# A change to a kernel

A Trainium2 kernel in raw Bass. Each change is traced through the code before it is run; then its result is given, and at the end why.

## The inputs

From the reference program:

~~~python
D_MODEL = 1024
BATCH = 1
SEQ = 512
DEPTH = 2
DEC_BATCH = 8
DEC_SEQ = 4
PAST_LEN = 1024
PAGE_SIZE = 128
N_AB_LAYERS = (DEPTH + 1) // 2
N_C_LAYERS = DEPTH // 2
N_HEADS_A = 8
HEAD_DIM_A = 64
ATTN_W = N_HEADS_A * HEAD_DIM_A
MOBA_BLOCK = 256
MOBA_TOPK = 3
Q_CHUNK = 32
CONV_CH = D_MODEL // 2
CONV_W = 3
IN_AB = 3 * ATTN_W + 3 * CONV_CH
CHUNK_C = 128
N_GROUPS_C = 8
C_WIDTH = D_MODEL
C_GROUP = C_WIDTH // N_GROUPS_C
D_FF = 4 * D_MODEL
EPS = 1e-6
kernel_name = "moba_shortconv_gmlp_hybrid_step"
_drawn_inputs = setup_inputs
def setup_inputs(seed: int = 0) -> dict:
    key = jax.random.key(seed)
    ks = jax.random.split(key, 24)
    n_pages = PAST_LEN // PAGE_SIZE
    n_used = DEC_BATCH * n_pages
    n_pool = n_used + n_used // 4
    page_table = jax.random.permutation(ks[0], n_pool)[:n_used].reshape(DEC_BATCH, n_pages).astype(jnp.int32)
    def nrm(k, shape, scale=1.0):
        return jax.random.normal(k, shape, jnp.float32) * scale
    return {
        "x_prompt": nrm(ks[1], (BATCH, SEQ, D_MODEL)),
        "x_sample": nrm(ks[2], (DEC_BATCH, DEC_SEQ, D_MODEL)),
        "cache_k": nrm(ks[3], (N_AB_LAYERS, n_pool, PAGE_SIZE, N_HEADS_A, HEAD_DIM_A)),
        "cache_v": nrm(ks[4], (N_AB_LAYERS, n_pool, PAGE_SIZE, N_HEADS_A, HEAD_DIM_A)),
        "state_conv": nrm(ks[5], (N_AB_LAYERS, DEC_BATCH, CONV_W - 1, CONV_CH)),
        "page_table": page_table,
        "c_prompt": nrm(ks[6], (BATCH, D_MODEL)),
        "c_sample": nrm(ks[7], (DEC_BATCH, D_MODEL)),
        "norm_g": 1.0 + nrm(ks[8], (DEPTH, 2, D_MODEL), 0.02),
        "w_ada": nrm(ks[9], (DEPTH, D_MODEL, 6 * D_MODEL), D_MODEL ** -0.5),
        "b_ada": nrm(ks[10], (DEPTH, 6 * D_MODEL), 0.02),
        "w_in_ab": nrm(ks[11], (N_AB_LAYERS, D_MODEL, IN_AB), D_MODEL ** -0.5),
        "conv_w": nrm(ks[12], (N_AB_LAYERS, CONV_W, CONV_CH), CONV_W ** -0.5),
        "w_out_ab": nrm(ks[13], (N_AB_LAYERS, ATTN_W + CONV_CH, D_MODEL), (ATTN_W + CONV_CH) ** -0.5),
        "w_in_c": nrm(ks[14], (N_C_LAYERS, D_MODEL, 2 * C_WIDTH), D_MODEL ** -0.5),
        "g_v": 1.0 + nrm(ks[15], (N_C_LAYERS, C_WIDTH), 0.02),
        "w_s": nrm(ks[16], (N_C_LAYERS, N_GROUPS_C, CHUNK_C, CHUNK_C), CHUNK_C ** -0.5),
        "b_s": 1.0 + nrm(ks[17], (N_C_LAYERS, N_GROUPS_C, CHUNK_C), 0.02),
        "w_out_c": nrm(ks[18], (N_C_LAYERS, C_WIDTH, D_MODEL), C_WIDTH ** -0.5),
        "w_ff1": nrm(ks[19], (DEPTH, D_MODEL, D_FF), D_MODEL ** -0.5),
        "w_ff2": nrm(ks[20], (DEPTH, D_FF, D_MODEL), D_FF ** -0.5),
        "g_final": 1.0 + nrm(ks[21], (D_MODEL,), 0.02),
    }
def setup_inputs(seed=0):
    import zlib
    import numpy as np
    out = dict(_drawn_inputs(seed))
    spreads = {}
    factors = {'g_v': 2.883, 'b_s': 7.503, 'g_final': 2.733}
    for name, (base, spread) in spreads.items():
        noise = np.random.default_rng([zlib.crc32(name.encode()), seed]).standard_normal(out[name].shape)
        drawn = base * np.exp(spread * noise) if base else spread * noise
        out[name] = __import__('jax').numpy.asarray(drawn.astype(out[name].dtype))
    for name, factor in factors.items():
        out[name] = (out[name] * factor).astype(out[name].dtype)
    return out
~~~

## The kernel

This version passes the check below. Parts that the changes do not touch are left out, as marked.

~~~python
import concourse.bass as bass
from concourse import mybir
from contextlib import ExitStack
import numpy as np
D = 1024
KC = D // 128
NH, HD = 8, 64
SEQ = 512
NB, NT = 8, 4
PAGE, NPAGES = 128, 8
PAST = PAGE * NPAGES
POOL_PAGES = 80
NTOK = SEQ + NB * NT
# ... lines 14 to 22 left out
def trunk_kernel(nc, a, out):
# ... lines 24 to 62 left out
    ab = place("ab", [128, 24, NTOK])
# ... lines 64 to 72 left out
    x_tok = place("x_tok", [128, 4, D], at=B0)
# ... lines 74 to 82 left out
    dist = place("dist", [128, 512])
    head_mask = place("head_mask", [128, 512])
    own_bias = place("own_bias", [128, 16])
    slopes = place("slopes", [128, NH])
    pages_ix = place("pages_ix", [1, 128], i32)
    ident = place("ident", [128, 128])
    ones = place("ones", [128, 128])
    rank4 = place("rank4", [128, 4])
    rep4 = place("rep4", [4, 32])
    blk_mask = place("blk_mask", [32, 32])
    tri = place("tri", [128, 128])
# ... lines 94 to 101 left out
    adaT = place("adaT", [128, 96, 9])
    amod = place("amod", [128, KC, 9])
    eps_t = place("eps", [128, 1])
    past_off = place("past_off", [128, 4])
    slope_row = place("slope_row", [128, 1])
# ... lines 107 to 116 left out
    hf = place("hf", [128, 2, NTOK], at=S0 + 4352)
    lnt = place("lnt", [128, NTOK], at=S0 + 8704)
    rstd = place("rstd", [128, NTOK], at=S0 + 10880)
    uu = place("uu", [128, 2, NTOK], at=S0 + 13056)
# ... lines 121 to 146 left out
    sm = place("sm", [128, 2, 32], at=S0 + 26176)
    s_own = place("s_own", [128, 2, 16], at=S0 + 26432)
    k_row = place("k_row", [128, 256], at=S0 + 27968)
# ... lines 150 to 163 left out
    with ctx:
# ... lines 165 to 167 left out
        AP, TP = XA[:, 0, :], XA[:, 1, :]
        def sem(name):
            return ctx.enter_context(nc.semaphore(name))
        raw_in = [sem("raw_in0"), sem("raw_in1")]
        hi_done, lo_done = sem("hi_done"), sem("lo_done")
        unit_done = sem("unit_done")
        psum_free = sem("psum_free")
        res_tmp, relu_r, relu_hi, hid_rdy = sem("res_tmp"), sem("relu_r"), sem("relu_hi"), sem("hid_rdy")
        up_t, up_ff, v_t, gt_t = sem("up_scaled"), sem("up_squared"), sem("v_scaled"), sem("gate_scaled")
# ... lines 177 to 183 stand in the diff
        half_pe, half_cp, half_T = sem("half_pe"), sem("half_copied"), sem("half_T")
        APPLY = ("u", "sm", "hf")
        EARLY = ("y", "yh", "yl", "sh", "sl")
        NORM_KEYS = [("mod", "st", "rs", "hi", "h") + APPLY]
        NORM_KEYS += [("mod", "sq", "acc", "st", "rs") + k for k in (APPLY + EARLY, EARLY, APPLY + EARLY)]
        norm = [{k: sem(f"norm{n}_{k}") for k in keys} for n, keys in enumerate(NORM_KEYS)]
        fin = {k: sem(f"fin_{k}") for k in ("zero", "g", "tp", "cp", "gm", "sq", "rs", "y")}
        out_done = sem("out_done")
        y_out = sem("y_out")
        tma_pe, tma_ev = sem("tma_pe"), sem("tma_ev")
        tmb_pe, tmb_ev = sem("tmb_pe"), sem("tmb_ev")
        st_in, gm_in, ws_in = sem("st_in"), sem("gm_in"), sem("ws_in")
        pg_in = [sem(f"pg_in{i}") for i in range(8)]
        vq_in = [sem("vq_in0"), sem("vq_in1"), sem("vq_in2")]
        page_free, v_used = sem("page_free"), sem("v_used")
        q_rdy, kt_act, kt_dve, s_pe = sem("q_rdy"), sem("kt_act"), sem("kt_dve"), sem("s_pe")
        sd = [sem("s_dve0"), sem("s_dve1")]
        s_exp, p_pe, p_act, o_pe, o2_pe = sem("s_exp"), sem("p_pe"), sem("p_act"), sem("o_pe"), sem("o2_pe")
        own_pe, own_sb = sem("own_pe"), sem("own_sb")
        a_s, a_max, a_nrm, a_exp, a_tp, a_ev, a_ev2, a_o, a_out, mix_hi, mix_rdy = (sem(n) for n in (
# ... lines 204 to 208 left out
        cv, cv_pe, cv_ev = sem("conv_pool"), sem("conv_pe"), sem("conv_ev")
        w_pe, w_dve, v_pe, v_act, v_dve, g_pe, g_s, g_hi, g_lo = (sem(n) for n in (
# ... lines 211 to 221 left out
        SHIFT = [0, 24, 48, 72]
        BANKS = [G[0][:, 0:512], G[0][:, 512:1024], G[1][:, 0:512], G[1][:, 512:1024]]
        def bt(ap):
            return ap.rearrange("p (b t) -> p b t", t=NT)
        def per_row(rows):
            return rows.unsqueeze(2).broadcast_to([128, NB, NT])
# ... lines 228 to 233 left out
        VB = [XA[:, :, :], ST[:, :, :]]
# ... lines 235 to 253 left out
            return v_third[:, b, :] if v_part(m) == 2 else kv_ring[:, 4 * v_part(m) + b, :]
        def v_before(m):
            return m - 1 if m < 3 else m - 3
# ... lines 257 to 263 stand in the diff
                ada_w[:, 0, :], ada_w[:, 1, :]]
        ADA1_IN = [(ada0_in[0], 48), (ada0_in[1], 48), (ada0_in[2], 48), (ada0_in[3], 48), (ada_in[0], 16), (ada_in[1], 16),
                   (ada0_in[2], 64), (ada0_in[3], 64)]
# ... lines 267 to 279 left out
        W_RAW = {"b1": (0, (0, 0)), "b21": (3, (1, 0)), "t4": (6, (1, 1))}
        W_SUMS = {"t12": (1, 2, 3), "t3b22": (4, 0, 4)}
# ... lines 282 to 289 left out
        def mix_src(c):
            return ab[:, c, :] if c < 4 else ab[:, 8 + c, :]
        block = ctx.enter_context(nc.Block())
        @block.sync
        def _(sp):
            sp.dma_start(c_rows[0:1, :], a["c_prompt"]).then_inc(c_in, 16)
# ... lines 296 to 302 stand in the diff
            sp.dma_start(vec_rows2[:, :], a["conv_w"].rearrange("l w (c n) -> (l w c) n", n=128)).then_inc(vec_in, 16)
            def load_panel(p, slot, src, wait=True):
                if wait:
                    sp.wait_ge(lo_done, 2 * p - 2)
                sp.dma_start(raw[:, slot, :, :], src).then_inc(raw_in[slot], 16)
            def two_panels(p, view, col, rows=None):
# ... lines 309 to 322 stand in the diff
            def k_index(g, quarter):
                m0 = 64 * g + 8 * quarter
                _, page = nc.values_load_multi_w_load_instructions(pages_ix[0:1, m0:m0 + 8], engines=(mybir.EngineType.SP,),
                                                                   min_val=0, max_val=POOL_PAGES - 1)
                return page
            def k_pages(g, quarter, page=None):
                pos = k_pos(g, 8 * quarter)
                page = k_index(g, quarter) if page is None else page
                for i in range(8):
                    sp.wait_ge(page_free, pos + i + 1)
                    sp.dma_start(kv_ring[:, (pos + i) % 8, :],
# ... lines 334 to 344 stand in the diff
            ab_panel(5)
            k_pages(0, 3)
            ab_panel(6)
            k_pages(1, 0)
            k_pages(1, 1)
            ab_panel(7)
            k_pages(1, 2)
            k_pages(1, 3)
            ab_panel(8)
            ab_panel(9)
            ab_panel(10)
            ab_panel(11)
            two_panels(12, panel["out_ab"], 0)
            two_panels(14, panel["out_ab"], 512)
            def load_ff(layer, p0):
                for b in range(4):
                    with sp.Fori(0, 2) as i:
                        two_panels(p0 + 8 * b + 2 * i, ff1_v[layer], 1024 * b + 512 * i)
                    with sp.Fori(0, 2) as i:
                        two_panels(p0 + 8 * b + 4 + 2 * i, ff2_v[layer], 512 * i, rows=KC * b)
            load_ff(0, T_FF0 // 2)
            for part, col in ((0, D), (4, 0)):
                with sp.Fori(0, 2) as i:
                    two_panels(T_C // 2 + part + 2 * i, panel["in_c"], col + 512 * i)
            with sp.Fori(0, 2) as i:
# ... lines 370 to 373 left out
            for tt in range(4):
                sp.wait_ge(fin["y"], tt + 1)
                sp.dma_start(out["y_prompt"][0, 128 * tt:128 * tt + 128, :], y_all[:, tt, :]).then_inc(y_out, 16)
            sp.wait_ge(fin["y"], 5)
            sp.dma_start(out["y_sample"].rearrange("b t n -> (b t) n"), y_all[0:32, 4, :]).then_inc(y_out, 16)
            sp.wait_ge(y_out, 80)
            sp.wait_ge(out_done, 16 * N_STORES)
        @block.gpsimd
        def _(pool):
# ... lines 383 to 386 left out
            def load_ada(c, slot, src):
                pool.wait_ge(ada_used, c - 1)
                pool.dma_start(ada_w[:, slot, :], src).then_inc(ada_in[slot], 16)
            ada_half = a["w_ada"][0].rearrange("(k p) (h n) -> p k h n", p=128, n=1024)
            ada_v = [a["w_ada"][l].rearrange("(k p) (g n) -> g p k n", p=128, n=2048) for l in range(2)]
            def add_squares(s, m):
                pool.wait_ge(s["sq"], m + 1)
                if m > 1:
                    pool.wait_ge(s["acc"], m - 1)
                nc.gpsimd.tensor_tensor(ssq[:, :], ssq[:, :], sq[:, m % 2, :], ALU.add).then_inc(s["acc"], 1)
            def norm_apply(nn, chunks=range(KC)):
# ... lines 398 to 403 stand in the diff
                    if nn == 0 and c >= 2:
                        pool.wait_ge(s["h"], c - 1)
                        pool.wait_ge(s["hi"], c - 1)
                    dst = hf[:, c % 2, SEQ:] if nn == 0 else h_all[:, c, SEQ:]
                    nc.gpsimd.tensor_tensor(bt(dst), bt(uu[:, c % 2, SEQ:]),
                                            per_row(amod[:, c, 1:9]), ALU.mult).then_inc(s["sm"], 1)
# ... lines 410 to 416 stand in the diff
                    pool.dma_start(ADA0[half][k].rearrange("p (s n) -> p s n", s=2),
                                   ada_col[:, k, 0:2, half, :]).then_inc(ada0_in[4 * half + k // 2], 16)
            def load_first(k):
# ... lines 420 to 437 left out
            def v_pages(m):
                m0 = 64 * (m // 8) + 32 + 4 * (m % 8)
                _, page = nc.values_load_multi_w_load_instructions(pages_ix[0:1, m0:m0 + 4], engines=(mybir.EngineType.Pool,),
# ... lines 441 to 445 left out
                for i in range(4):
                    if m in (3, 4):
# ... lines 448 to 454 stand in the diff
            pool.dma_start(st_rows[:, :], a["state_conv"][0].rearrange("b r n -> (b r) n")).then_inc(st_in, 16)
            for m in range(5, 8):
# ... lines 457 to 480 left out
            for ch in range(4):
# ... lines 482 to 486 left out
                did(nc.gpsimd.tensor_tensor(u_pad[:, 2:], ab[:, 16 + ch, 0:SEQ], ab[:, 20 + ch, 0:SEQ], ALU.mult))
# ... lines 488 to 490 left out
                for i in range(3):
                    dst = acc_cv if i == 0 else t_cv
# ... lines 493 to 495 left out
                    if i:
                        dst = acc_cv[:, :] if i == 1 else ab[:, 16 + ch, :]
# ... lines 498 to 549 left out
        def _(act):
            A = nc.scalar.activation
            def split_hi(u):
                q, s = u
                act.wait_ge(raw_in[(s // 2) % 2], 16 * q + 16)
                if not (isinstance(q, int) and 4 * q + s < 4):
                    act.wait_ge(unit_done, UD0 + 4 * q + s - 3)
                A(w_hi[:, s, :, :], raw[:, (s // 2) % 2, :, 128 * (s % 2):128 * (s % 2) + 128], ACT.Copy).then_inc(hi_done, 1)
# ... lines 558 to 563 left out
            def copy_out(t, slot, dst, idx):
                act.wait_ge(unit_done, UD0 + t + 1)
                A(dst[:, ds(idx, 1), :], gall[slot].unsqueeze(1), ACT.Copy).then_inc(psum_free, 1)
            def relu_at(n, which):
                return 8 * (n // 12 + 1) + 2 * n + which
            def form_hi(n, name):
                t = PAIR_T[n]
                p = t // 2
                k, src = W_RAW[name] if name in W_RAW else W_SUMS[name][:2]
# ... lines 573 to 580 left out
                if name in W_RAW:
                    act.wait_ge(raw_in[p % 2], 16 * (p // 2 + 1))
                    A(w_part(w_hi, k), w_quarter(raw, p, *src), ACT.Copy).then_inc(done, 1)
                else:
                    act.wait_ge(ws_add, WS_ADD0 + 4 * n + W_SUMS[name][2])
                    A(w_hi[:, slot, :, :], w_sum[:, src:src + 2, :, :].rearrange("p a k n -> p (a k) n"), ACT.Copy).then_inc(done, 1)
            def forms_even_hi(layer, i):
                Q, s = 4 * layer + i, norm[1 + 2 * layer]
                act.wait_ge(s["hf"], 2 * i + 1)
                act.wait_ge(s["sm"], 4 * i + 2)
# ... lines 591 to 593 left out
            def forms_odd_hi(layer, i):
# ... lines 595 to 602 left out
                act.wait_ge(s["hf"], 2 * i + 2)
                act.wait_ge(s["sm"], 4 * i + 4)
# ... lines 605 to 667 left out
            def ada_copy(g, dst=ada_sb):
                act.wait_ge(ada_used, 8 * g + 8)
                act.wait_ge(ada_tp, g)
                A(dst[:, :], AP[:, :], ACT.Copy).then_inc(ada_copied, 1)
# ... lines 672 to 678 left out
            def norm_rstd(s, dst=rstd):
# ... lines 680 to 682 left out
                A(dst[:, :], lnt[:, :], ACT.Exp, scale=-0.5).then_inc(s["rs"], 1)
            def y_hi(s, c):
                act.wait_ge(s["y"], 2 * c + 2)
                A(hn[:, c, 0, 0:NTOK], uu[:, c % 2, :], ACT.Copy).then_inc(s["yh"], 1)
            def shift_hi(nn, T, groups):
# ... lines 688 to 690 left out
                A(hn[:, :, 0, NTOK + NROW:NTOK + NROW + 1], adaT[:, SHIFT[nn]:SHIFT[nn] + KC, 0:1],
                  ACT.Copy).then_inc(norm[nn]["sh"], 1)
# ... lines 693 to 710 left out
            def early_relu(q, s, j, m, n, between=None):
                t = 4 * q + s
                split_hi(ahead(q, s))
# ... lines 714 to 716 left out
                A(rel[:, s % 2, 0:SEQ], t_up[:, s % 2, 0:SEQ], ACT.Relu, bias=b_col[:, s % 2, 0:1])
                A(rel[:, s % 2, SEQ:], t_up[:, s % 2, SEQ:], ACT.Relu).then_inc(relu_r, 1)
                act.wait_ge(relu_r, j + 1)
                A(hid[:, ds(m, 1), 0, :], rel[:, s % 2, :].unsqueeze(1), ACT.Square).then_inc(relu_hi, 1)
            def scaled_chunk(nn, c):
                s = norm[nn]
                act.wait_ge(s["u"], c + 1)
                A(h_all[:, c, 0:SEQ], uu[:, c % 2, 0:SEQ], ACT.Identity,
                  bias=adaT[:, SHIFT[nn] + c, 0:1], scale=amod[:, c, 0:1]).then_inc(s["hf"], 1)
            def apply_chunk(nn, c):
                s = norm[nn]
                sh = SHIFT[nn]
# ... lines 729 to 733 left out
                A(hf[:, c % 2, 0:SEQ], uu[:, c % 2, 0:SEQ], ACT.Identity,
                  bias=adaT[:, sh + c, 0:1], scale=amod[:, c, 0:1]).then_inc(s["hf"], 1)
                act.wait_ge(s["hf"], c + 1)
                act.wait_ge(s["sm"], 2 * c + 2)
                A(hn[:, c, 0, 0:NTOK], hf[:, c % 2, :], ACT.Copy).then_inc(s["hi"], 1)
            act.preload_act_table_set("natural_log_exp_and_others")
            act.wait_ge(pe_rows, 1)
# ... lines 741 to 748 stand in the diff
                A(x_junk[0:m, :], src, ACT.Square, accum_out=x_ss[0:m, 0, tt:tt + 1]).then_inc(x_sq, 1)
            act.wait_ge(x_sq, 5)
# ... lines 751 to 753 left out
            act.wait_ge(norm[0]["st"], 1)
            A(rstd[:, 0:SEQ], ST[:, 0, :], ACT.Copy).then_inc(norm[0]["rs"], 1)
            A(rstd[:, SEQ:], ST[:, 1, 0:32], ACT.Copy).then_inc(norm[0]["rs"], 1)
            act.wait_ge(half_pe, 1)
            A(ada_sb[:, 0:256], AP[:, 0:256], ACT.Copy).then_inc(half_cp, 1)
            split_hi((0, 0))
            split_hi((0, 1))
            for c in range(4):
                apply_chunk(0, c)
            act.wait_ge(ada_used, 8)
            A(ada_sb[:, 256:512], AP[:, 256:512], ACT.Copy).then_inc(ada_copied, 1)
# ... lines 765 to 771 stand in the diff
            def idx_of(t):
                return t if t < 12 else (t + 4 if t < 20 else t - 8)
            def k_even(g, n):
# ... lines 775 to 779 left out
            def exp_sample(g):
                act.wait_ge(sd[g], SD_EXP)
                A(s_sb[:, :], s_sb[:, :], ACT.Exp, bias=sm[:, g, 9:10], scale=SCALE, accum_out=sm[:, g, 10:11]).then_inc(s_exp, 1)
# ... lines 783 to 788 left out
            for t in range(4, 12):
                g, quarter = (t - 4) // 4, t % 4
                split_hi(ahead(t // 4, t % 4))
# ... lines 792 to 799 left out
                copy_out(t, 0, ab, t)
                if t == 6:
                    ada_copy(1, ada_sb1)
            split_hi(ahead(3, 0))
            for i in range(4):
                act.wait_ge(tma_pe, i + 1)
                dst = v_own if i < 2 else k_own
                A(dst[:, i % 2, :], TP[0:16, :], ACT.Copy).then_inc(tma_ev, 1)
# ... lines 808 to 820 left out
            for i in range(8):
                act.wait_ge(tmb_pe, i + 1)
                dst = k_tok if i < 4 else v_tok
                A(dst[:, i % 4, :], TMB[i], ACT.Copy).then_inc(tmb_ev, 1)
# ... lines 825 to 853 left out
            for p in range(NH // 2):
# ... lines 855 to 870 left out
                A(ab[:, p, 0:SEQ], OUTB, ACT.Copy).then_inc(a_out, 1)
# ... lines 872 to 885 left out
            def token_chunk(c, ps):
# ... lines 887 to 895 left out
                for tt in TILES[ps]:
                    m = 128 if tt < 4 else 32
                    src = VB[c % 2][:, 0, 128 * (tt % 2):128 * (tt % 2) + 128] if tt < 4 else VB[c % 2][0:32, 1, 0:128]
# ... lines 899 to 983 left out
        def _(dve):
            V = nc.vector
            def split_lo(u):
                q, s = u
                dve.wait_ge(hi_done, 4 * q + s + 1)
                V.tensor_tensor(w_lo[:, s, :, :], raw[:, (s // 2) % 2, :, 128 * (s % 2):128 * (s % 2) + 128],
                                w_hi[:, s, :, :].bitcast(f32), ALU.subtract).then_inc(lo_done, 1)
# ... lines 991 to 994 left out
            def step_resid(q, s, r, m, gate, last=False, between=None):
# ... lines 996 to 1002 left out
                V.tensor_tensor(bt(rtmp[:, :]), bt(gs[s % 2]),
                                per_row(adaT[:, ds(gate + m, 1), 1:9].rearrange("p a r -> p (a r)")), ALU.mult).then_inc(res_tmp, 1)
                xp = x[:, ds(m, 1), 0:SEQ].rearrange("p a n -> p (a n)")
                V.scalar_tensor_tensor(xp, gp[s % 2], adaT[:, ds(gate + m, 1), 0:1].rearrange("p a r -> p (a r)"), xp,
                                       ALU.mult, ALU.add).then_inc(res_tmp, 1)
                dve.wait_ge(res_tmp, 2 * r + 1)
                xs = x[:, ds(m, 1), SEQ:].rearrange("p a n -> p (a n)")
                V.tensor_tensor(xs, xs, rtmp[:, :], ALU.add).then_inc(psum_free, 1)
# ... lines 1011 to 1019 left out
            def norm_mod(nn, groups):
# ... lines 1021 to 1023 left out
                V.scalar_tensor_tensor(amod[:, :, :], adaT[:, base + 8:base + 16, :], 1.0,
                                       vec[:, 96 + 8 * nn:104 + 8 * nn].unsqueeze(2).broadcast_to([128, KC, 9]),
                                       ALU.add, ALU.mult).then_inc(s["mod"], 1)
                dve.wait_ge(s["mod"], 1)
            def front(nn, c):
                s = norm[nn]
                if c >= 2:
                    dve.wait_ge(s["hf"], c - 1)
                    dve.wait_ge(s["sm"], 2 * c - 3)
                V.tensor_tensor(uu[:, c % 2, :], x[:, c, :], rstd[:, :], ALU.mult).then_inc(s["u"], 1)
# ... lines 1034 to 1048 left out
            def y_front(nn, c, t):
# ... lines 1050 to 1053 left out
                V.tensor_scalar(uu[:, c % 2, 0:SEQ], x[:, c, 0:SEQ], amod[:, c, 0:1], None, ALU.mult).then_inc(s["y"], 1)
                V.tensor_tensor(bt(uu[:, c % 2, SEQ:]), bt(x[:, c, SEQ:]), per_row(amod[:, c, 1:9]), ALU.mult).then_inc(s["y"], 1)
# ... lines 1056 to 1060 left out
            def resid_and_y(T, nn, groups, r0, gate):
# ... lines 1062 to 1071 left out
                for m in range(KC):
                    t = T + m
                    def between():
# ... lines 1075 to 1079 left out
                        if nn == 2 and m == 4:
                            dve.wait_ge(w_pe, 1)
                            for half in range(2):
                                V.tensor_tensor(ws_T[:, 4 * half:4 * half + 4, :],
                                                XA[:, half, :].rearrange("p (g t) -> p g t", g=4),
                                                tri[:, :].unsqueeze(1).broadcast_to([128, 4, 128]), ALU.mult).then_inc(w_dve, 1)
# ... lines 1086 to 1088 left out
            def early_relu(q, s, j, jn, m, n):
# ... lines 1090 to 1097 left out
                V.tensor_tensor(bt(t_up[:, s % 2, SEQ:]), bt(t_up[:, s % 2, SEQ:]), per_row(b_col[:, s % 2, 1:9]),
                                ALU.add).then_inc(up_t, 1)
# ... lines 1100 to 1111 left out
            V.tensor_scalar(c_exp[:, :, :], c_exp[:, :, :], 1.0, None, ALU.add).then_inc(dve_c, 1)
# ... lines 1113 to 1117 left out
            for c in range(KC):
                dve.wait_ge(pe_x, c + 1)
                V.tensor_copy(x[:, c, :], G[c % 2][:, 0:NTOK]).then_inc(x_cp, 1)
                if c == 4:
                    dve.wait_ge(c_in, 48)
# ... lines 1123 to 1128 left out
            def half_turn(half):
                dve.wait_ge(half_pe, 2) if half == 0 else dve.wait_ge(ada_tp, 1)
                for m in range(2):
                    for part in range(2):
                        base = 8 * part + 4 * half
                        ins = V.tensor_tensor(
                            adaT[:, base:base + 4, :].rearrange("p (j m) r -> p j m r", m=2)[:, :, m, :],
# ... lines 1136 to 1138 left out
                            ALU.add)
# ... lines 1140 to 1142 left out
                V.scalar_tensor_tensor(amod[:, c0:c0 + 4, :], adaT[:, 8 + c0:12 + c0, :], 1.0,
                                       vec[:, 96 + c0:100 + c0].unsqueeze(2).broadcast_to([128, 4, 9]),
                                       ALU.add, ALU.mult).then_inc(norm[0]["mod"], 1)
                dve.wait_ge(norm[0]["mod"], half + 1)
# ... lines 1147 to 1152 stand in the diff
            split_lo((0, 1))
            for c in range(1, 4):
                front(0, c + 1)
                back(0, c)
            front(0, 5)
            half_turn(1)
            for c in range(4, KC):
                if 5 < c + 1 < KC:
# ... lines 1161 to 1168 stand in the diff
                dve.wait_ge(q_rdy, 1)
                for g in range(2):
                    for hh in range(2):
                        rows = slice(64 * hh, 64 * hh + 64)
                        qd = q_bd[rows, g, :, :].rearrange("p r (b h t) -> p r b h t", b=4, h=8)
                        for pr in range(4):
                            ins = V.tensor_scalar(qd[:, pr, :, 2 * pr + hh, :],
                                                  ab[rows, pr, SEQ + 16 * g:SEQ + 16 * g + 16].rearrange("p (b t) -> p b t", t=NT),
# ... lines 1177 to 1184 left out
            def k_odd(g, m):
                dve.wait_ge(page_free, 8 + k_pos(g, m) + 1)
                if m % 8 == 1 and (g or m > 1):
                    dve.wait_ge(s_pe, 4 * g + m // 8)
                b, pg = m // 2 % 4, m % 2
# ... lines 1190 to 1195 stand in the diff
                did(g, V.tensor_reduce(sm[:, g, 2 * i:2 * i + 2], ST[:, i, :].rearrange("p (b n) -> p b n", b=2), AX.X, ALU.add))
                did(g, V.scalar_tensor_tensor(s_sb[:, 512 * i:512 * i + 512].rearrange("p (b n) -> p b n", b=2),
                                              k_row[:, :].unsqueeze(1).broadcast_to([128, 2, 256]), slope_row[:, 0:1],
                                              ST[:, i, :].rearrange("p (b n) -> p b n", b=2), ALU.mult, ALU.add))
            def lowest_block(g):
# ... lines 1201 to 1204 left out
                did(g, V.tensor_reduce(sm[:, g, 4:5], sm[:, g, 0:4], AX.X, ALU.min))
                after(g)
            def block_bias(g):
                did(g, V.scalar_tensor_tensor(sm[:, g, 12:16], sm[:, g, 0:4], sm[:, g, 4:5], rank4[:, :], ALU.is_le, ALU.mult))
                after(g)
                did(g, V.tensor_reduce(sm[:, g, 5:6], sm[:, g, 12:16], AX.X, ALU.max))
                after(g)
                did(g, V.tensor_scalar(sm[:, g, 16:20], sm[:, g, 12:16], sm[:, g, 5:6], NEG, ALU.is_equal, ALU.mult))
                after(g)
                did(g, V.tensor_tensor(sm[:, g, 20:24], sm[:, g, 16:20], past_off[:, :], ALU.add))
                after(g)
                did(g, V.tensor_reduce(sm[:, g, 28:29], s_sb[:, PAST:], AX.X, ALU.max))
            def block_maxima(g):
                for blk in range(4):
                    cols = s_sb[:, 256 * blk:256 * blk + 256]
                    did(g, V.tensor_tensor_reduce(out=cols, in0=cols, in1=sm[:, g, 20 + blk:21 + blk].broadcast_to([128, 256]),
                                                  scale=1.0, scalar=-3e38, op0=ALU.add, op1=ALU.max,
                                                  accum_out=sm[:, g, 24 + blk:25 + blk]))
                after(g)
                did(g, V.tensor_reduce(sm[:, g, 8:9], sm[:, g, 24:29], AX.X, ALU.max))
                after(g)
                did(g, V.tensor_scalar(sm[:, g, 9:10], sm[:, g, 8:9], -SCALE, None, ALU.mult))
# ... lines 1227 to 1240 left out
            def place_o(g):
                dve.wait_ge(o2_pe, g + 1)
                for hh in range(2):
                    rows = slice(64 * hh, 64 * hh + 64)
                    src = TP[rows, 0:128].rearrange("p (b h t) -> p b h t", b=4, h=8)
# ... lines 1246 to 1249 left out
            for t in range(4, 12):
                g, quarter = (t - 4) // 4, t % 4
                step_copy(t // 4, t % 4)
                for k in range(4):
# ... lines 1254 to 1260 left out
                    if t == 8 and k == 0:
                        dve.wait_ge(own_pe, 1)
                        V.tensor_tensor(s_own[:, 0, :], AP[:, 0:16], own_bias[:, :], ALU.add).then_inc(own_sb, 1)
                        V.tensor_tensor(s_own[:, 1, :], AP[:, 16:32], own_bias[:, :], ALU.add).then_inc(own_sb, 1)
# ... lines 1265 to 1285 left out
            def maxima(h):
# ... lines 1287 to 1289 left out
                V.tensor_scalar(dist_h[:, :], dist[:, :], slopes[:, h:h + 1], None, ALU.mult).then_inc(a_max, 1)
# ... lines 1291 to 1295 left out
                for i in (1, 0, 2, 3):
                    w = 128 * (i + 1)
                    V.tensor_tensor_reduce(
                        out=P[:, hp, QOFF[i]:QOFF[i] + w], in0=SCB[hp][i], in1=dist_h[:, 384 - 128 * i:512],
                        scale=1.0, scalar=-3e38, op0=ALU.add, op1=ALU.max, accum_out=pm[:, hp, i:i + 1]).then_inc(a_max, 1)
# ... lines 1301 to 1351 left out
            def form_lo(n, name):
                t = PAIR_T[n]
                p = t // 2
                k, src = W_RAW[name] if name in W_RAW else W_SUMS[name][:2]
# ... lines 1356 to 1368 left out
            def weight_sums(n, first=True, last=True):
                t = PAIR_T[n]
                p = t // 2
                if first:
                    dve.wait_ge(raw_in[p % 2], 16 * (p // 2 + 1))
                    if n:
                        dve.wait_ge(lo_form, LO_FORM0 + 3 * n)
                        dve.wait_ge(lo_done, PAIR_T[n - 1] + 1)
                    flat = raw[:, p % 2, :, :].rearrange("p (k o) (m n) -> p o m k n", o=2, m=2)
                    V.tensor_tensor(w_sum[:, 0, :, :], flat[:, 0, 0, :, :], flat[:, 0, 1, :, :], ALU.add).then_inc(ws_add, 1)
# ... lines 1379 to 1460 left out
            def part_resid(t, ps, m, r, gate):
# ... lines 1462 to 1468 left out
                if ps == 0:
                    V.scalar_tensor_tensor(xp, rows, adaT[:, gate + m, 0:1], xp, ALU.mult, ALU.add).then_inc(psum_free, 1)
# ... lines 1471 to 1473 left out
                V.scalar_tensor_tensor(xp, rows[:, 0:256], adaT[:, gate + m, 0:1], xp, ALU.mult, ALU.add).then_inc(res_tmp, 1)
                dve.wait_ge(res_tmp, 2 * r + 1)
                V.tensor_tensor(x[:, m, SEQ:], x[:, m, SEQ:], rtmp[:, :], ALU.add).then_inc(psum_free, 1)
# ... lines 1477 to 1484 left out
            def last_sum(ps):
                t0, t1 = TILES[ps][0], TILES[ps][-1] + 1
                dve.wait_ge(fin["sq"], KC * ps + KC)
                V.tensor_reduce(fin_r[:, 0, t0:t1], fin_ss[:, :, t0:t1].rearrange("p c t -> p t c"), AX.X,
                                ALU.add).then_inc(fin["rs"], 1)
# ... lines 1490 to 1495 left out
            def ff(layer, T0, R0):
# ... lines 1497 to 1500 left out
                dve.wait_ge(norm[nn]["rs"], 2)
# ... lines 1502 to 1507 left out
                def down(b):
                    n = 4 * fast_ix(layer, b + 1)
                    for s in range(8):
                        t = T0 + 16 * b + 8 + s
                        def between():
# ... lines 1513 to 1523 left out
                            if s == 4:
                                dve.wait_ge(norm[nn]["hf"], KC)
                                dve.wait_ge(norm[nn]["sm"], 2 * KC)
# ... lines 1527 to 1553 left out
            dve.wait_ge(norm[2]["rs"], 2)
# ... lines 1555 to 1575 left out
            def v_norm(tt):
                m = 128 if tt < 4 else 32
                dve.wait_ge(v_act, 3 * tt + 3)
                dst = vn[:, tt, :] if tt < 4 else vns[:, :]
                V.scalar_tensor_tensor(dst, VB[tt % 2][0:m, :, :].rearrange("p a n -> p (a n)"), vst[0:m, 2, tt:tt + 1],
                                       gv_row[0:m, :], ALU.mult, ALU.mult).then_inc(v_dve, 1)
            def gate(g):
                dve.wait_ge(g_pe, g + 1)
                V.tensor_tensor(gate_s[:, g % 2, 0:SEQ].rearrange("p (a n) -> p a n", n=128),
                                VB[g % 2][:, 0, :].rearrange("p (a n) -> p a n", n=128),
                                bs_row[:, g, :].unsqueeze(1).broadcast_to([128, 4, 128]), ALU.add).then_inc(g_s, 1)
                V.tensor_tensor(bt(gate_s[:, g % 2, SEQ:]), bt(VB[g % 2][:, 1, 0:32]),
                                bs_row[:, g, 0:NT].unsqueeze(1).broadcast_to([128, NB, NT]), ALU.add).then_inc(g_s, 1)
# ... lines 1589 to 1594 left out
            for m in range(8):
# ... lines 1596 to 1606 left out
                V.tensor_tensor(bt(gated[:, SEQ:]), bt(gated[:, SEQ:]), per_row(b_col[:, m % 2, 1:9]), ALU.add).then_inc(gt_t, 1)
                V.scalar_tensor_tensor(gated[:, 0:SEQ], gated[:, 0:SEQ], b_col[:, m % 2, 0:1], gate_s[:, m % 2, 0:SEQ],
                                       ALU.add, ALU.mult).then_inc(gt_t, 1)
                dve.wait_ge(gt_t, 5 * m + 4)
                V.tensor_tensor(gated[:, SEQ:], gated[:, SEQ:], gate_s[:, m % 2, SEQ:], ALU.mult).then_inc(gt_t, 1)
# ... lines 1612 to 1620 left out
        def _(pe):
# ... lines 1622 to 1634 left out
            def unit(q, s, rhs, wait_k=None, slot=None, korder=range(KC), rows=0):
                t = 4 * q + s
                pe.wait_ge(lo_done, t + 1)
                if slot is None:
                    pe.wait_ge(psum_free, t + 1)
                for n, k in enumerate(korder):
                    if wait_k:
                        wait_k(n)
                    if n == 0 and slot is not None:
                        pe.wait_ge(psum_free, t + 2)
# ... lines 1645 to 1655 stand in the diff
                if k == 0:
                    pe.wait_ge(ada_copied, g)
                for j in range(4):
# ... lines 1659 to 1661 left out
            def ada_turn(g, src=ada_sb):
                pe.wait_ge(ada_copied, g + 1)
                pe.wait_ge(ada_T, g)
                for m in range(4):
                    ins = tr(TP[:, 128 * m:128 * m + 128], src[:, 128 * m:128 * m + 128], ident[:, :])
                ins.then_inc(ada_tp, 1)
            def early_unit(T, nn):
                s = norm[nn]
# ... lines 1670 to 1689 left out
            pe.wait_ge(c_in, 48)
# ... lines 1691 to 1710 left out
                             ada_sb[:, 256 * half + 128 * m:256 * half + 128 * m + 128], ident[:, :])
                ins.then_inc(ada_tp if half else half_pe, 1)
            pe.wait_ge(dve_init, 4)
# ... lines 1714 to 1720 stand in the diff
                for tt in range(4):
                    tr(G[c % 2][:, 128 * tt:128 * tt + 128], x_tok[:, tt, 128 * c:128 * c + 128], ident[:, :])
                tr(G[c % 2][:, 512:544], xs_tok[:, 128 * c:128 * c + 128], ident[0:32, 0:32]).then_inc(pe_x, 1)
            pe.wait_ge(vec_in, 48)
# ... lines 1725 to 1728 left out
            for tt in range(4):
                mm(ST[:, 0, 128 * tt:128 * tt + 128], ones[:, :], x_diag[:, tt, :], start=True, stop=True)
# ... lines 1731 to 1740 stand in the diff
                    half_products(1)
                if n == 3:
# ... lines 1743 to 1746 left out
                pe.wait_ge(norm[0]["h"], n + 1)
# ... lines 1748 to 2085 left out
            def v_turn(tt):
# ... lines 2087 to 2091 left out
                for ch in range(KC):
                    m = 128 if tt < 4 else 32
                    src = tok(v_T, ch, tt) if tt < 4 else v_T[:, ch, SEQ:]
# ... lines 2095 to 2170 left out
~~~

## The check

Each version is built for the chip and then run in the instruction-level simulator with its race detector on. The run must end, and the outputs must be finite and agree with the reference within bounds. A version can fail by a data race, a semaphore race, a deadlock, NaN or inf, wrong values, a read of memory that it has not written, or a refusal by the build. The simulator fills memory that was never written with NaN and refuses most reads of bytes that still belong to an earlier tile. The race detector takes semaphore waits and drains, with what follows from them, as order. Queue order serves between TensorE's matmuls and transposes, except in the row-tile case below; on another engine it does not order a compute instruction's write after an earlier compute instruction's read, whatever the distance. It also counts as data races, when nothing orders them, two engines on one PSUM bank and 32-partition quadrant, reads included; two matmuls from different row tiles of one tiling mode into one bank and quadrant; and two Pool instructions in which different Q7 cores both read or both write the same 16 partitions, the cores being counted from each operand's start partition. A wait on an engine's compute instruction covers its earlier compute instructions. Most reads of SBUF or PSUM bytes last written under another tensor's name are refused, padding included.

## Change 1, to the kernel above

~~~diff
--- before.py
+++ after.py
@@ -177,7 +177,8 @@
         ada0_in = [sem(f"ada0_in{k}") for k in range(KC)]
         ada_in = [sem("ada_in0"), sem("ada_in1")]
         ada_used, ada_copied, ada_tp, ada_T = sem("ada_used"), sem("ada_copied"), sem("ada_tp"), sem("ada_T")
-        c_in, vec_in, const_in, x_in = sem("c_in"), sem("vec_in"), sem("const_in"), sem("x_in")
+        c_in, vec_in, const_in, x_in, x_head, ix_in = (sem(n) for n in (
+            "c_in", "vec_in", "const_in", "x_in", "x_head", "ix_in"))
         pe_rows, act_c, dve_c, dve_init = (sem("pe_rows"), sem("act_c"), sem("dve_c"),
                                                         sem("dve_init"))
         pe_x, x_cp, x_sq, x_dg = sem("pe_x"), sem("x_cp"), sem("x_squares"), sem("x_diag")
@@ -257,7 +258,7 @@
         VQ_COUNT = [sum(v_part(i) == v_part(m) for i in range(m + 1)) for m in range(16)]
         CV_STEPS = 14
         N_STORES = 2 + 2 + 4 + 4 + 2 + 1
-        N_CONST = 12
+        N_CONST = 11
         ADA0 = [[ada_1[:, k, :] for k in range(KC)], [ada_2a[:, k, :] for k in range(4)] + [ada_2b[:, k, :] for k in range(4)]]
         KV_OUT = 4
         ADA1 = [ada_e[0][:, :], ada_e[1][:, :], ada_w[:, 0, :], ada_w[:, 1, :], ada_v0[0][:, :], ada_v0[1][:, :],
@@ -296,7 +297,7 @@
             sp.dma_start(c_rows[1:9, :], a["c_sample"]).then_inc(c_in, 16)
             sp.dma_start(ident[:, :], a["k_ident"]).then_inc(c_in, 16)
             for tt in range(4):
-                sp.dma_start(x_tok[:, tt, :], a["x_prompt"][0, 128 * tt:128 * tt + 128, :]).then_inc(x_in, 16)
+                sp.dma_start(x_tok[:, tt, :], a["x_prompt"][0, 128 * tt:128 * tt + 128, :]).then_inc(x_head if tt < 2 else x_in, 16)
             sp.dma_start(xs_tok[:, :], a["x_sample"].rearrange("b t n -> (b t) n")).then_inc(x_in, 16)
             sp.dma_start(vec_rows[0:96, :], a["b_ada"].rearrange("l (c n) -> (l c) n", n=128)).then_inc(vec_in, 16)
             sp.dma_start(vec_rows[96:128, :], a["norm_g"].rearrange("l s (c n) -> (l s c) n", n=128)).then_inc(vec_in, 16)
@@ -309,14 +310,16 @@
                 for s in range(2):
                     src = view[:, :, ds(col + 256 * s, 256)] if rows is None else view[:, ds(rows, KC), ds(col + 256 * s, 256)]
                     load_panel(p + s, s, src)
+            sp.wait_ge(x_head, 32)
             load_panel(0, 0, panel["in_ab"][:, :, 0:256], wait=False)
+            sp.dma_start(pages_ix[:, :], a["page_order"]).then_inc(ix_in, 16)
             sp.wait_ge(ada0_in[5], 32)
             load_panel(1, 1, panel["in_ab"][:, :, 256:512], wait=False)
-            for dst, src in ((dist, "k_dist"), (head_mask, "k_head_mask"), (own_bias, "k_own_bias"), (slopes, "k_slopes"),
-                             (rank4, "k_rank4"), (k_row, "k_row"), (past_off, "k_past_off"),
-                             (slope_row, "k_slope_row"), (rep4, "k_rep4"), (blk_mask, "k_blk_mask"), (tri, "k_tri"),
-                             (pages_ix, "page_order")):
-                sp.dma_start(dst[:, :], a[src]).then_inc(const_in, 16)
+            def load_consts():
+                for dst, src in ((dist, "k_dist"), (head_mask, "k_head_mask"), (own_bias, "k_own_bias"), (slopes, "k_slopes"),
+                                 (rank4, "k_rank4"), (k_row, "k_row"), (past_off, "k_past_off"),
+                                 (slope_row, "k_slope_row"), (rep4, "k_rep4"), (blk_mask, "k_blk_mask"), (tri, "k_tri")):
+                    sp.dma_start(dst[:, :], a[src]).then_inc(const_in, 16)
             AB_PANEL = [0, 256, 512, 768, 1024, 1280, 2048, 2304, 2560, 2816, 1536, 1792]
             def ab_panel(p):
                 load_panel(p, p % 2, panel["in_ab"][:, :, AB_PANEL[p]:AB_PANEL[p] + 256])
@@ -334,11 +337,12 @@
                                  a["cache_k"][0].rearrange("a p h d -> a p (h d)")[ds(page[i], 1), :, :]
                                  .rearrange("a p n -> (a p) n")).then_inc(pg_in[(pos + i) % 8], 16)
             ab_panel(2)
-            sp.wait_ge(const_in, 16 * N_CONST)
+            sp.wait_ge(ix_in, 16)
             first_pages = k_index(0, 0)
             sp.wait_ge(norm[0]["h"], KC)
+            ab_panel(3)
             k_pages(0, 0, first_pages)
-            ab_panel(3)
+            load_consts()
             ab_panel(4)
             k_pages(0, 1)
             k_pages(0, 2)
@@ -398,6 +402,8 @@
                 s = norm[nn]
                 base = SHIFT[nn]
                 for c in chunks:
+                    if nn == 0 and c == 0:
+                        continue
                     if nn == 0 and c == 4:
                         pool.wait_ge(s["mod"], 2)
                     pool.wait_ge(s["u"], c + 1)
@@ -410,7 +416,7 @@
                     pool.wait_ge(s["sm"], 2 * c + 1)
                     nc.gpsimd.tensor_tensor(bt(dst), bt(dst),
                                             per_row(adaT[:, base + c, 1:9]), ALU.add).then_inc(s["sm"], 1)
-            pool.wait_ge(c_in, 48)
+            pool.wait_ge(x_head, 32)
             ada_col = a["w_ada"][0].rearrange("(k p) (s h n) -> p k s h n", p=128, h=2, n=512)
             for half in range(2):
                 for k in range(KC):
@@ -448,7 +454,7 @@
                         pool.wait_ge(page_free, 8 + 56 + 4 * (m - 3) + i + 1)
                     pool.dma_start(v_slot(m, i), a["cache_v"][0].rearrange("a p h d -> a p (h d)")[ds(page[i], 1), :, :]
                                    .rearrange("a p n -> (a p) n")).then_inc(vq_in[v_part(m)], 16)
-            pool.wait_ge(const_in, 16 * N_CONST)
+            pool.wait_ge(ix_in, 16)
             for m in range(5):
                 v_pages(m)
             pool.wait_ge(s_pe, 8)
@@ -741,8 +747,10 @@
             act.wait_ge(dve_init, 4)
             A(c_exp[:, :, :], AP[:, 0:72].rearrange("p (k r) -> p k r", r=9), ACT.Exp, scale=-1.0).then_inc(act_c, 1)
             A(c_tr[:, :, :], AP[:, 0:72].rearrange("p (k r) -> p k r", r=9), ACT.Copy).then_inc(act_c, 1)
-            act.wait_ge(x_in, 80)
+            act.wait_ge(x_head, 32)
             for tt in range(5):
+                if tt == 2:
+                    act.wait_ge(x_in, 48)
                 m, src = (128, x_tok[:, tt, :]) if tt < 4 else (32, xs_tok[:, :])
                 if tt:
                     act.wait_ge(x_sq, tt)
@@ -765,7 +773,9 @@
             split_hi((0, 2))
             for c in range(4, KC):
                 apply_chunk(0, c)
-            for t in range(3):
+            split_hi((0, 3))
+            copy_out(0, 0, ab, 0)
+            for t in range(1, 3):
                 step_copy(t // 4, t % 4, t)
             copy_out(3, 1, ab, 3)
             split_hi(ahead(0, 3))
@@ -1147,6 +1157,10 @@
             half_turn(0)
             dve.wait_ge(norm[0]["rs"], 2)
             front(0, 0)
+            dve.wait_ge(norm[0]["u"], 1)
+            V.tensor_tensor(bt(hf[:, 0, SEQ:]), bt(uu[:, 0, SEQ:]), per_row(amod[:, 0, 1:9]), ALU.mult).then_inc(norm[0]["sm"], 1)
+            dve.wait_ge(norm[0]["sm"], 1)
+            V.tensor_tensor(bt(hf[:, 0, SEQ:]), bt(hf[:, 0, SEQ:]), per_row(adaT[:, SHIFT[0], 1:9]), ALU.add).then_inc(norm[0]["sm"], 1)
             front(0, 1)
             split_lo((0, 0))
             back(0, 0)
@@ -1161,8 +1175,9 @@
                     front(0, c + 1)
                 back(0, c)
             split_lo((0, 2))
+            split_lo((0, 3))
             V.memset(q_bd[:, :, :, :], 0.0).then_inc(q_rdy, 1)
-            for t in range(4):
+            for t in range(1, 4):
                 step_copy(t // 4, t % 4)
             def spread_q():
                 dve.wait_ge(psum_free, 2 + 4)
@@ -1190,6 +1205,8 @@
                 V.tensor_copy(kT[:, :, b, 128 * pg:128 * pg + 128],
                               KTB[1].rearrange("p (r n) -> p r n", r=4)).then_inc(kt_dve, 1)
             def two_blocks(g, i):
+                if g + i == 0:
+                    dve.wait_ge(const_in, 16 * N_CONST)
                 dve.wait_ge(s_pe, 4 * g + 2 * i + 2)
                 if g and i == 0:
                     dve.wait_ge(p_pe, 3)
@@ -1645,11 +1662,12 @@
                     products(t, s, s % 2 if slot is None else slot, k, rhs, n == 0, n == KC - 1, rows)
             def pair(q, rhs, wait_k, korder=range(KC)):
                 t = 4 * q
-                pe.wait_ge(lo_done, t + 2)
                 pe.wait_ge(psum_free, t + 2)
                 for n, k in enumerate(korder):
                     wait_k(n)
                     for s in range(2):
+                        if n == 0:
+                            pe.wait_ge(lo_done, t + s + 1)
                         products(t + s, s, s, k, rhs, n == 0, n == KC - 1)
             def ada_chunk(g, k, first=False):
                 pe.wait_ge(ada_in[k % 2], 64 * (g - 2) + 16 * (k // 2) + 32)
@@ -1714,7 +1732,8 @@
             pe.wait_ge(dve_c, 3)
             for _ in range(64):
                 tr(ST[:, 1, 128:256], ident[:, :], ident[:, :])
-            pe.wait_ge(x_in, 80)
+            pe.wait_ge(x_head, 32)
+            pe.wait_ge(x_in, 48)
             for c in range(KC):
                 if c >= 2:
                     pe.wait_ge(x_cp, c - 1)
@@ -1731,10 +1750,10 @@
             mm(ST[:, 1, 0:32], ones[0:32, :], x_diag[0:32, 4, 0:32], start=True, stop=True).then_inc(norm[0]["st"], 1)
             half_products(0, range(4, KC))
             pe.wait_ge(x_cp, KC)
-            for _ in range(16):
+            for _ in range(4):
                 tr(G[1][:, 896:1024], ident[:, :], ident[:, :])
             half_turn(0)
-            for _ in range(40):
+            for _ in range(28):
                 tr(G[1][:, 896:1024], ident[:, :], ident[:, :])
             def first_rows(n):
                 if n == 2:
~~~

### Trace

1. The hunks in order:
   - New semaphores `x_head` and `ix_in`.
   - `N_CONST` goes from 12 to 11.
   - `x_tok` tiles 0 and 1 now signal `x_head`.
   - SP waits `x_head` before panel 0 and loads `pages_ix` early on `ix_in`. The other constants move into `load_consts()`, after `k_pages(0, 0)`, and `ab_panel(3)` moves ahead of those pages.
   - Pool skips chunk 0 of `norm_apply(0)`, starts on `x_head`, and waits `ix_in` before V pages.
   - ACT squares two tiles before `x_in`, and its first step is written out.
   - DVE takes chunk 0's sample modulation and an explicit `split_lo((0, 3))`, and waits for constants in `two_blocks(0, 0)`.
   - PE's `pair` waits `lo_done` per unit. PE's x waits are split, and dummy transposes fall from 16 to 4 and from 40 to 28.

2. Input counts. Tiles 0 and 1 give `x_head` 2*16 = 32. Tiles 2 and 3 plus `xs_tok` give `x_in` 3*16 = 48. ACT reads tiles 0 and 1 after 32, and at `tt == 2` it waits 48, which covers 2, 3 and the sample. PE waits for both. Each wait asks for its semaphore's full total, so a partial DMA count cannot satisfy it. The Trainium skill's DMA page says only the full completion count means that all the data has landed, and this form obeys it.

3. Pool's lost `c_in` wait. What follows is the series of `ADA0` loads from DRAM into ada buffers, which read none of `c_rows` or `ident`. The printed consumers of those, PE and DVE, keep their own `wait_ge(c_in, 48)`.

4. `pages_ix`. One DMA gives `ix_in` 16. SP waits 16 before `k_index(0, 0)` and Pool waits 16 before `v_pages(0)`. Could Pool's removed `const_in` wait have protected a V slot from PE's reads of ada data? Before those DMAs SP had waited only on input arrivals, never on a PE reader. It carried no such order, so none is lost. The slot guards in `v_pages` are partly left out and unchanged.

5. Constants. The list is dist, head_mask, own_bias, slopes, rank4, k_row, past_off, slope_row, rep4, blk_mask, tri: 11 entries, 176 in all, equal to `16 * N_CONST`. Formerly every page load came after SP's constant wait, so DVE's reads were ordered through the pages. Is that order replaced? `two_blocks` with `g + i == 0` waits 176 before reading `k_row` and `slope_row`. `rank4` and `past_off` in `block_bias` come later on DVE, because they need the `sm` sums that `two_blocks` produces. `own_bias` is read at `t == 8`. `two_blocks(0, 0)` needs `s_pe` 2, reached in the group-0 quarters of t = 4 to 7, though its call line is left out. `dist`, `slopes` and `tri` are read by later DVE phases. The readers of `head_mask`, `rep4` and `blk_mask` are left out. Nothing printed reads a constant before the new wait.

6. Can that wait hang? SP reaches `load_consts()` after `ab_panel(3)` and eight page loads, which wait `page_free` 1 to 8. Those waits stood there before, and none of the printed early work consumes a constant. `ab_panel(3)` waits `lo_done` 2*3-2 = 4, the split of units 2 and 3 from panel 1. DVE does `split_lo((0, 3))` right after `split_lo((0, 2))`, needing `hi_done` 4. ACT gives that with `split_hi((0, 3))`, whose wait is only `raw_in[1]` 16, already loaded as panel 1. No edge comes back to SP, so the chain ends.

7. Unit 3's splits. ACT does units 0, 1, 2, then explicitly 3, then copies unit 0, then steps 1 and 2. The later printed `split_hi(ahead(0, 3))` and the guard `UD0 + 4 * q + s - 3` fit an `ahead` distance of three, so step 0 held exactly unit 3. DVE's loop likewise drops t = 0. The DVE `step_copy` body is left out; by name and count it supplies one `lo_done` each. The sequence is then 1, 2, 3, 4 with `range(1, 4)` giving 5, 6, 7. `copy_out(0, 0, ab, 0)` keeps slot 0 and one `psum_free` increment.

8. Chunk 0 on DVE, where `sm` gains a second incrementer. DVE: `front(0, 0)` makes `u` 1. The wait on 1 covers the write of `uu[:, 0]` and earlier DVE work. The multiply writes `hf[:, 0, SEQ:]` and makes `sm` 1, and the wait on 1 orders the in-place add, which makes `sm` 2. Only then does `front(0, 1)` make `u` 2. Pool starts at c = 1 and waits `u` 2; a wait on a DVE compute instruction covers its earlier compute instructions, so both increments precede Pool's 3. Pool then waits 2*1+1 = 3 for its own multiply. Can Pool's increments meet ACT's wait of 2 early? They begin after 2 is reached, so no.

9. Buffer reuse around it. `front(0, 2)` overwrites `uu[:, 0]` after `sm` 1 and `hf` 1; DVE's read of its sample columns finished at `sm` 1. ACT copies `hf[:, 0, :]` only after `sm` 2 and its own `hf` 1. Pool's c = 2 rewrites that slot after `h` 1 and `hi` 1, both later than `back(0, 0)` and the ACT copy. Middle trip c = 4: Pool still waits `mod` 2 and `u` 5, with `sm` going to 9 and 10. Last, c = 7, it ends at 16, the old total.

10. Operands of those two instructions. All are SBUF fp32 views of [128, 8, 4] starting at partition 0, so the Vector skill's quadrant warning does not apply. `adaT` column 0 and `amod` chunk 0 were written in `half_turn(0)`, which ends with a wait on `mod` 1.

11. `pair`. At n = 0, s = 0 it waits `lo_done` t+1, and s = 1 waits t+2. For t = 0 unit 0 starts with `w_lo[:, 0]` and `w_hi[:, 0]` ready, and unit 1 waits 2. DVE's `split_lo((0, 1))` waits only `hi_done` 2, which ACT issued before its applies. Later k need no more waits. `psum_free` t+2 still stands before both.

12. Dummy transposes. They still follow `x_cp` KC and write an unused part of `G[1]`. Their number carries no semaphore, so it changes time only.

13. Weighing. The riskiest new access is DVE's chunk-0 write of `hf` with shared use of `sm`. It is closed by `dve.wait_ge(norm[0]["u"], 1)`, `dve.wait_ge(norm[0]["sm"], 1)` and Pool's wait on `u` 2. The residual risk is a constant's reader in a left-out line that relied on the page order. The forecast is a pass.

Verdict before the run: it passes the check (chance of passing: 82 in 100).

### Result

The version passed the check.

## Why change 1 passed

A near version failed with a semaphore race:

~~~text
SemaphoreRace: Pool (I-1882) waits for semaphore $131 x_in >= 32, which can be met by SP (I-180) (incremented it to 16), SP (I-181) (incremented it to 32) and also by SP (I-183) (incremented it to 64), SP (I-184) (incremented it to 80): on hardware the wait may pass after either.
~~~

From that version to this one:

~~~diff
--- before.py
+++ after.py
@@ -178,5 +178,6 @@
         ada_in = [sem("ada_in0"), sem("ada_in1")]
         ada_used, ada_copied, ada_tp, ada_T = sem("ada_used"), sem("ada_copied"), sem("ada_tp"), sem("ada_T")
-        c_in, vec_in, const_in, x_in = sem("c_in"), sem("vec_in"), sem("const_in"), sem("x_in")
+        c_in, vec_in, const_in, x_in, x_head, ix_in = (sem(n) for n in (
+            "c_in", "vec_in", "const_in", "x_in", "x_head", "ix_in"))
         pe_rows, act_c, dve_c, dve_init = (sem("pe_rows"), sem("act_c"), sem("dve_c"),
                                                         sem("dve_init"))
@@ -297,5 +298,5 @@
             sp.dma_start(ident[:, :], a["k_ident"]).then_inc(c_in, 16)
             for tt in range(4):
-                sp.dma_start(x_tok[:, tt, :], a["x_prompt"][0, 128 * tt:128 * tt + 128, :]).then_inc(x_in, 16)
+                sp.dma_start(x_tok[:, tt, :], a["x_prompt"][0, 128 * tt:128 * tt + 128, :]).then_inc(x_head if tt < 2 else x_in, 16)
             sp.dma_start(xs_tok[:, :], a["x_sample"].rearrange("b t n -> (b t) n")).then_inc(x_in, 16)
             sp.dma_start(vec_rows[0:96, :], a["b_ada"].rearrange("l (c n) -> (l c) n", n=128)).then_inc(vec_in, 16)
@@ -310,7 +311,7 @@
                     src = view[:, :, ds(col + 256 * s, 256)] if rows is None else view[:, ds(rows, KC), ds(col + 256 * s, 256)]
                     load_panel(p + s, s, src)
-            sp.wait_ge(x_in, 48)
+            sp.wait_ge(x_head, 32)
             load_panel(0, 0, panel["in_ab"][:, :, 0:256], wait=False)
-            sp.dma_start(pages_ix[:, :], a["page_order"]).then_inc(c_in, 16)
+            sp.dma_start(pages_ix[:, :], a["page_order"]).then_inc(ix_in, 16)
             sp.wait_ge(ada0_in[5], 32)
             load_panel(1, 1, panel["in_ab"][:, :, 256:512], wait=False)
@@ -337,5 +338,5 @@
                                  .rearrange("a p n -> (a p) n")).then_inc(pg_in[(pos + i) % 8], 16)
             ab_panel(2)
-            sp.wait_ge(c_in, 64)
+            sp.wait_ge(ix_in, 16)
             first_pages = k_index(0, 0)
             sp.wait_ge(norm[0]["h"], KC)
@@ -416,5 +417,5 @@
                     nc.gpsimd.tensor_tensor(bt(dst), bt(dst),
                                             per_row(adaT[:, base + c, 1:9]), ALU.add).then_inc(s["sm"], 1)
-            pool.wait_ge(x_in, 32)
+            pool.wait_ge(x_head, 32)
             ada_col = a["w_ada"][0].rearrange("(k p) (s h n) -> p k s h n", p=128, h=2, n=512)
             for half in range(2):
@@ -454,5 +455,5 @@
                     pool.dma_start(v_slot(m, i), a["cache_v"][0].rearrange("a p h d -> a p (h d)")[ds(page[i], 1), :, :]
                                    .rearrange("a p n -> (a p) n")).then_inc(vq_in[v_part(m)], 16)
-            pool.wait_ge(c_in, 64)
+            pool.wait_ge(ix_in, 16)
             for m in range(5):
                 v_pages(m)
@@ -747,6 +748,8 @@
             A(c_exp[:, :, :], AP[:, 0:72].rearrange("p (k r) -> p k r", r=9), ACT.Exp, scale=-1.0).then_inc(act_c, 1)
             A(c_tr[:, :, :], AP[:, 0:72].rearrange("p (k r) -> p k r", r=9), ACT.Copy).then_inc(act_c, 1)
-            act.wait_ge(x_in, 80)
+            act.wait_ge(x_head, 32)
             for tt in range(5):
+                if tt == 2:
+                    act.wait_ge(x_in, 48)
                 m, src = (128, x_tok[:, tt, :]) if tt < 4 else (32, xs_tok[:, :])
                 if tt:
@@ -1730,5 +1733,6 @@
             for _ in range(64):
                 tr(ST[:, 1, 128:256], ident[:, :], ident[:, :])
-            pe.wait_ge(x_in, 80)
+            pe.wait_ge(x_head, 32)
+            pe.wait_ge(x_in, 48)
             for c in range(KC):
                 if c >= 2:
~~~

The place most easily broken is the early wait on only part of the input loads. Pool, SP and ACT now start after x tiles 0 and 1, while tiles 2, 3 and `xs_tok` are still in flight. In the near version all five DMAs signalled `x_in`, and Pool had `pool.wait_ge(x_in, 32)`. The message says this wait can be met by SP (I-180) and (I-181), and also by (I-183) and (I-184). Nothing orders the increments of those DMAs, so a count of 32 does not name the first two.

Here `.then_inc(x_head if tt < 2 else x_in, 16)` splits them. `x_head` receives exactly 2*16 = 32 and `x_in` 3*16 = 48. Every printed wait, `wait_ge(x_head, 32)` and `wait_ge(x_in, 48)`, asks for the whole total, so only one set of increments can meet it. The near version's SP wait of 48 out of 80 had the same form, though the message names only Pool's.

`pages_ix` likewise has its own `ix_in` with total 16. In the near version it shared `c_in`. The rule comes from the message. The Trainium skill's DMA page agrees: DMAs in flight on one semaphore can fill each other's counts, and they do not finish in issue order.

On a chip. No chip run of this version is shown, and a pass in the simulator leaves that open.

The trace in hindsight. The forecast was right. Step 2 decided it: it counted `x_head` to 32 and `x_in` to 48 and noted that each wait asks for its semaphore's full total. Step 4 did the same for `ix_in` at 16. Steps 8 and 9 soundly closed the second incrementer of `sm`: DVE reaches 2 before Pool's increment to 3, and the total stays 16.

Step 7 rested on the left-out `step_copy` body and `ahead`. Step 5 rested on left-out readers of `head_mask`, `rep4` and `blk_mask` and on the unseen call place of `two_blocks`. The pass settles these doubts for the simulator: no reader ran before its constants, and the split counts matched.

To carry over. When a change lets an engine start after only some of several DMAs in flight, check that those DMAs have a semaphore of their own and that each wait asks for its full total, or that each increment a wait does not count is ordered after the wait or after the increments it counts.
